# A change to a kernel

A Trainium2 kernel in raw Bass. Each change is traced through the code before it is run; then its result is given, and at the end why.

## The inputs

From the reference program:

~~~python
D_MODEL = 1024
BATCH = 1
SEQ = 512
DEPTH = 1
DEC_BATCH = 8
DEC_SEQ = 4
PAST_LEN = 2048
PAGE_SIZE = 128
HEAD_DIM = 64
D_ATT = D_MODEL
N_ATT_HEADS = D_ATT // HEAD_DIM
D_SSM = D_MODEL
N_SSM_HEADS = D_SSM // HEAD_DIM
N_SSM_GROUPS = 2
D_STATE = 128
CONV_WIDTH = 4
CONV_DIM = D_SSM + 2 * N_SSM_GROUPS * D_STATE
SSD_CHUNK = 128
D_MIX = D_ATT + D_SSM
DILATED_CONFIGS = ((128, 1), (512, 4), (2048, 16))
MAX_WINDOW = 2048
ATT_BLOCK = 128
PEER_HEADS = 8
PEER_NKEYS = 128
PEER_EXPERTS = PEER_NKEYS * PEER_NKEYS
PEER_TOPK = 16
PEER_DKEY = 256
PEER_BLOCK = 128
LN_EPS = 1e-5
RMS_EPS = 1e-5
ALPHA = (2 * DEPTH) ** 0.25
BETA = (8 * DEPTH) ** -0.25
Q_OFF = 0
K_OFF = D_ATT
V_OFF = 2 * D_ATT
Z_OFF = 3 * D_ATT
XBC_OFF = Z_OFF + D_SSM
DT_OFF = XBC_OFF + CONV_DIM
N_IN = DT_OFF + N_SSM_HEADS
kernel_name = 'hybrid_ssd_dilated_peer_step'
~~~

The reference program's inputs, by name, type and shape:

~~~text
x_prompt: float32 [1, 512, 1024]
x_sample: float32 [8, 4, 1024]
cache_k: float32 [1, 8, 2048, 16, 64]
cache_v: float32 [1, 8, 2048, 16, 64]
state_conv: float32 [1, 8, 3, 1536]
state_ssm: float32 [1, 8, 16, 64, 128]
w_in: float32 [1, 1024, 5648]
conv_w: float32 [1, 1536, 4]
conv_b: float32 [1, 1536]
dt_bias: float32 [1, 16]
a_log: float32 [1, 16]
d_skip: float32 [1, 16]
ssm_norm_g: float32 [1, 1024]
w_out: float32 [1, 2048, 1024]
ln1_g: float32 [1, 1024]
ln1_b: float32 [1, 1024]
peer_wq: float32 [1, 1024, 2048]
peer_keys: float32 [1, 2, 128, 128]
peer_u: float32 [1, 16384, 1024]
peer_v: float32 [1, 16384, 1024]
ln2_g: float32 [1, 1024]
ln2_b: float32 [1, 1024]
~~~

## The kernel

This version passes the check below. Parts that the changes do not touch are left out, as marked.

~~~python
import math
from contextlib import ExitStack
import numpy as np
import concourse.bass as bass
from concourse import mybir
F32 = mybir.dt.float32
U32 = mybir.dt.uint32
F32R = mybir.dt.float32r
I32 = mybir.dt.int32
ALU = mybir.AluOpType
ACT = mybir.ActivationFunctionType
AX = mybir.AxisListType
P = 128
D = 1024
DC = D // P
SEQ, NB, NT = 512, 8, 4
NS = NB * NT
TOK = SEQ + NS
HALF = TOK // 2
QT = SEQ // P
TILES = QT + 1
H, E = 16, 64
GR, N = 2, 128
# ... lines 24 to 41 left out
FOLD = P // NS
RING = 8
SLOTS_S = SLOTS // FOLD
def rows(i):
    return P if i < QT else NS
# ... lines 47 to 61 left out
def constants():
# ... lines 63 to 73 left out
    same = (l // NT == i // NT) & (l < NS) & (i < NS)
# ... lines 75 to 77 left out
    cols = {
        "fold": np.tile(np.eye(NS, dtype=np.float32), (FOLD, 1)),
# ... lines 80 to 99 left out
        self.sem, self.base, self.n = sem, 0, 0
# ... lines 101 to 104 left out
    def wait(self, eng):
        eng.wait_ge(self.sem, self.base + self.n)
    def enter(self, i, per):
        self.outer, self.per = self.base + self.n, per
# ... lines 109 to 112 left out
def layer(nc, t):
    ctx = ExitStack()
    with ctx:
        def sem(name):
            return ctx.enter_context(nc.semaphore(name))
# ... lines 118 to 125 left out
        with nc.sbuf_tensor("arena", [P, 206 * KW], F32) as arena:
# ... lines 127 to 133 left out
        def cut(at, *dims):
            n = int(np.prod(dims))
            assert at * KW + n <= 206 * KW, (at, dims)
            return shaped(arena[:, int(at * KW):int(at * KW) + n], dims)
# ... lines 138 to 142 left out
        def const(name):
            at, w = CONST_AT[name]
            return consts[:, at:at + w]
        ident, ones = const("ident"), const("ones")
# ... lines 147 to 149 left out
        mixT = cut(84, 16, TOK)
# ... lines 151 to 174 left out
        dtb, alog, dskip = small(60, H), small(76, H), small(92, H)
# ... lines 176 to 179 left out
        eacs, wend, etot = small(456, H), small(472, H), small(488, H)
# ... lines 181 to 184 left out
        bank = ctx.enter_context(nc.psum_tensor("bank", [P, 8, 512], F32))
# ... lines 186 to 208 left out
        def copy_cache(sp, side, x):
            src, dst = (("cache_k", "o_ks"), ("cache_vall", "o_vsall"))[side]
            cutout = lambda ap, lo: ap.rearrange("b s d -> b (s d)")[:, bass.ds(x * CHUNK + lo, CHUNK)]\
                .rearrange("b (s n) -> s b n", n=PIECE)
            sp.dma_start(cutout(t[dst], 0), cutout(t[src], NT * D)).then_inc(copied, 16)
# ... lines 214 to 232 left out
        def act_project(act):
            for c in range(DC):
                act.wait_ge(x_in[c // 4], 16)
                act.copy(xs[0][:, c, 0:TOK], xraw[:, c]).then_inc(x_hi, 1)
            act.wait_ge(dtw_in, 32)
            act.copy(dtw[0], dtw_raw).then_inc(x_hi, 1)
            def hi(x, s, free):
                act.wait_ge(w_raw[s], x * 16 + 16)
                act.wait_ge(*free)
                act.copy(ws[0][:, s], wraw[:, s]).then_inc(w_hi, 1)
# ... lines 243 to 302 left out
        def dve_project(dve):
# ... lines 304 to 320 left out
            with dve.Fori(0, VG // 2) as x:
                for n in range(2 * TILES):
                    s, i = n // TILES, n % TILES
                    dve.wait_ge(rows_ready, x * 10 + (n + 1))
                    dve.tensor_copy(vz[0:rows(i), i, bass.ds(x * 512 + s * 256, 256)], bank[0:rows(i), 4 + n % 2, 0:2 * P]).then_inc(rows_kept, 1)
        after = {}
# ... lines 327 to 391 left out
        def sp_states(sp):
# ... lines 393 to 397 left out
            sp.wait_ge(rows_kept, 4 * TILES + 2)
# ... lines 399 to 419 left out
        def sp_attend(sp):
            sp.wait_ge(rows_ready, VG * TILES)
# ... lines 422 to 442 left out
            sp.wait_ge(rows_kept, VG * TILES + 2)
# ... lines 444 to 456 left out
        def pool_qdiag0(pool):
            pool.wait_ge(rows_ready, VG * TILES)
# ... lines 459 to 462 left out
        def pe_attend(pe):
            pe.wait_ge(feat_kept, FT + 2)
            pe.wait_ge(rows_kept, VG * TILES + 2)
# ... lines 466 to 565 left out
        def dve_attend(dve):
            def bias(n):
# ... lines 568 to 574 left out
                dve.scalar_tensor_tensor(sst[:, n % 3, 0:k], bank[:, n % 2, 0:k], E ** -0.5, bst[:, h % 2, SEQ - k:SEQ],
                                         ALU.mult, ALU.add).then_inc(s_free, 1)
                dve.wait_ge(s_free, n + 1)
                dve.tensor_reduce(nmax[:, n % 4:n % 4 + 1], sst[:, n % 3, 0:k], AX.X, ALU.max, negate=True).then_inc(max_ready, 1)
            def norm(n):
                k = (n % QT + 1) * P
                dve.wait_ge(exp_done, n + 1)
                dve_chain(dve.reciprocal(rden[:, n % 4:n % 4 + 1], den[:, n % 4:n % 4 + 1]))
                dve_chain.wait(dve)
                dve.tensor_scalar(sst[:, n % 3, 0:k], sst[:, n % 3, 0:k], rden[:, n % 4:n % 4 + 1], None, ALU.mult).then_inc(scaled, 1)
            def place_q(b):
                if b >= 2:
                    dve.wait_ge(k_used, 4 * (b - 1))
                for r in range(2):
                    dve.tensor_copy(by_chunk(qflat[b % 2][E * r:E * r + E], r),
                                    qk[E * r:E * r + E, 0:DC, SEQ + b * NT:SEQ + (b + 1) * NT].rearrange("p (g c) n -> p g c n", g=2)).then_inc(qd_ready, 1)
            def dec_bias(b):
# ... lines 592 to 597 left out
                dve.scalar_tensor_tensor(sdec[:, KEYS:KALL], bank[:, 6, NEWK:NEWK + NS], E ** -0.5, sbias[:, own:own + NS],
                                         ALU.mult, ALU.add).then_inc(d_biased, 1)
                dve.wait_ge(d_biased, b + 1)
                dve.tensor_reduce(dmax, sdec, AX.X, ALU.max, negate=True).then_inc(d_max, 1)
            def dec_norm(b):
# ... lines 603 to 605 left out
                dve.tensor_scalar(sdec, sdec, drec, None, ALU.mult).then_inc(d_scaled, 1)
# ... lines 607 to 637 left out
        def act_attend(act):
# ... lines 639 to 643 left out
            def keep(n):
# ... lines 645 to 648 left out
                act.copy(ptst[:, n % 2, 0:k], bank[:, 2 + n % 2, 0:k]).then_inc(pt_kept, 1)
            def out(h):
                r = slice(E * (h % 2), E * (h % 2) + E)
                act.wait_ge(pv_done, QT * (h + 1))
                act.copy(mixT[r, h // 2, 0:SEQ], bank[r, 4, :]).then_inc(att_kept, 1)
# ... lines 654 to 656 left out
            def dec_kept(b, second):
                act.wait_ge(d_turned, 2 * b + 1 + second)
                if not second:
                    if b:
                        act.wait_ge(d_pv, b)
                    act.copy(ptdec[:, 0:4], bank[:, 7, :].rearrange("p (k n) -> p k n", n=P)).then_inc(d_kept, 1)
                else:
                    act_chain(act.copy(ptdec[:, 4:KB], bank[:, 7, 0:(KB - 4) * P].rearrange("p (k n) -> p k n", n=P)))
                    act.copy(ptnew[0:NS], bank[0:NS, 7, 3 * P:4 * P]).then_inc(d_kept, 1)
            act.wait_ge(ks_turned, 1)
            act.copy(ksam.rearrange("p (b n) -> p b n", b=2), bank[0:NS, 5:7, :]).then_inc(ks_kept, 1)
# ... lines 668 to 681 left out
        class Events:
            def __init__(self, sem, names):
                self.sem, self.counts, n = sem, {}, 0
                for i in range(TILES):
# ... lines 686 to 689 left out
            def count_done(self, i, name, instruction):
                self.seen += 1
                assert self.counts[i, name] == self.seen, (i, name)
                instruction.then_inc(self.sem, 1)
            def wait(self, eng, i, name):
                eng.wait_ge(self.sem, self.counts[i, name])
# ... lines 696 to 710 stand in the diff
        hn_stored = [sem(f"hn_stored{s}") for s in range(2)]
        xtok, btok = cut(10, D), cut(18, GR, N)
        xdt, xw = cut(20, D), cut(24, D)
        hT = cut(28, 2, D)
        yb, yu = cut(36, D), cut(40, D)
        esb, xsb, msb = cut(153, 2, 4, P), cut(157, 2, 4, P), cut(161, 2, 4, P)
        cbs = cut(165, GR, P)
        normg, zs = cut(166, D), cut(170, D)
        yo = cut(174, D)
        h0, hn = cut(179, 2, D), cut(187, 2, D)
        cm = cut(195, GR, NB, NS)
        bm = cut(197, NB, GR * N)
        ssq = stat[:, 0:2]
        rstd = stat[:, 2:4]
        def per_head(v, r, heads=H):
            return v.unsqueeze(2).to_broadcast([r, heads, E])
        def by_head(a, r):
            return a[0:r].rearrange("p (h e) -> p h e", e=E)
        def two_banks(b, r):
            return bank[0:r, b:b + 2, :].rearrange("p b (h e) -> p (b h) e", e=E)
        def sp_ssd(sp):
# ... lines 732 to 747 stand in the diff
            dve_ssd.wait(act, QT, f"hn{b}")
            act.dma_start(t["o_hs"][b], hn[:, b % 2]).then_inc(hn_stored[b % 2], 16)
        def pool_ssd_run(pool):
            pool.wait_ge(d_out, D_DONE)
            pool.wait_ge(att_kept, H)
            pool.wait_ge(dve_chain.sem, after["dA"])
            pool.memset(hT[:, 0], 0.0).then_inc(zeroed, 1)
            for i in range(TILES):
                r, sfx = rows(i), "" if i < QT else "_s"
                if i == QT:
                    pool_ssd.count_done(i, "dam", pool.tensor_tensor(
                        dAm[0:r].rearrange("p (b h) -> p b h", h=H), dA[0:r, i].unsqueeze(1).to_broadcast([r, NB, H]),
                        const("seqrow")[0:r].unsqueeze(2).to_broadcast([r, NB, H]), ALU.mult))
                    for g in range(GR):
                        pool_ssd.count_done(i, f"cmask{g}", pool.tensor_tensor(
                            cm[:, g], xc[:, 10 + g, SEQ:].unsqueeze(1).to_broadcast([P, NB, NS]),
                            const("seqcol").rearrange("p (b n) -> p b n", n=NS), ALU.mult))
                for q in heads4:
                    if q >= 2:
                        pe_ssd.wait(pool, i, f"seg{q - 2}")
                    elif i > 0:
                        pe_ssd.wait(pool, i - 1, f"seg{q + 2}")
# ... lines 770 to 775 stand in the diff
            for i in range(TILES):
                r, sfx, c0 = rows(i), "" if i < QT else "_s", i * P
                def seg(q):
                    pool_ssd.wait(pe, i, f"X{q}")
                    if q >= 2:
                        act_ssd.wait(pe, i, f"E{q - 2}")
                    o = bank[0:r, 4 + q % 2, 0:4 * r].rearrange("p (h n) -> p h n", n=r)
                    pe.matmul(o, ones[0:r, 0:r], xsb[0:r, q % 2, :, 0:r], start=True, stop=False)
                    pe.matmul(o, const("ntri" + sfx)[0:r, 0:r], dA[0:r, i, 4 * q:4 * q + 4].unsqueeze(2).to_broadcast([r, 4, r]),
                              start=False, stop=False)
                    pe_ssd.count_done(i, f"seg{q}", pe.matmul(o, ident[0:r, 0:r],
                                  const("hide" + sfx)[0:r, 0:r].unsqueeze(1).to_broadcast([r, 4, r]), start=False, stop=True))
                def intra(q):
                    dve_ssd.wait(pe, i, f"M{q}")
                    for k in range(4):
                        h = 4 * q + k
# ... lines 792 to 803 stand in the diff
                for c in range(8):
                    pe.transpose(bank[0:r, c // 4, (c % 4) * P:(c % 4 + 1) * P], xc[:, c, c0:c0 + r], ident)
                for g in range(GR):
                    mm = pe.transpose(bank[0:r, 2, g * N:(g + 1) * N], xc[:, 8 + g, c0:c0 + r], ident)
                pe_ssd.count_done(i, "x_turned", mm)
                if i == 0:
                    pe.wait_ge(dve_chain.sem, after["dA"])
                pe.matmul(bank[0:r, 3, 0:H], const("tri" + sfx)[0:r, 0:r], dA[0:r, i], start=True, stop=True)
                end = ones if i < QT else const("same_s")
                mm = pe.matmul(bank[0:r, 3, H:2 * H], end[0:r, 0:r], dA[0:r, i], start=True, stop=True)
                if i == QT:
                    pool_ssd.wait(pe, i, "dam")
                    mm = pe.matmul(bank[:, 3, 2 * H:2 * H + NB * H], ones[0:r, :], dAm[0:r], start=True, stop=True)
                pe_ssd.count_done(i, "sums", mm)
                act_ssd.wait(pe, i, "b_kept")
                for g in range(GR):
                    mm = pe.matmul(bank[0:r, 2, g * r:(g + 1) * r], xc[:, 8 + g, c0:c0 + r], xc[:, 10 + g, c0:c0 + r],
                                   start=True, stop=True)
                pe_ssd.count_done(i, "cb", mm)
# ... lines 823 to 830 stand in the diff
                        pe.wait_ge(zeroed, 5)
                    else:
                        dve_ssd.wait(pe, i - 1, "hn")
                    for g in range(GR):
                        mm = pe.matmul(bank[:, g, :], xc[:, 10 + g, c0:c0 + r], hT[:, i % 2, g * 512:(g + 1) * 512], start=True, stop=True)
                    pe_ssd.count_done(i, "inter", mm)
# ... lines 837 to 839 left out
                seg(3)
                intra(2)
                intra(3)
                if i < QT:
                    act_ssd.wait(pe, i, "E3")
# ... lines 845 to 870 stand in the diff
                    pe_ssd.wait(act, i - 1, "state")
                act_ssd.count_done(i, "x_kept", act.copy(xtok[0:r].rearrange("p (b n) -> p b n", b=2), bank[0:r, 0:2, :]))
                act_ssd.count_done(i, "b_kept", act.copy(btok[0:r], bank[0:r, 2, 0:GR * N].rearrange("p (g n) -> p g n", n=N)))
                pe_ssd.wait(act, i, "sums")
                act_ssd.count_done(i, "eacs", act.activation(eacs[0:r], bank[0:r, 3, 0:H], ACT.Exp))
                if i < QT:
                    act_ssd.count_done(i, "etot", act.activation(etot, bank[:, 3, H:2 * H], ACT.Exp))
                else:
# ... lines 879 to 887 stand in the diff
                    pe_ssd.wait(act, i, f"seg{q}")
                    if q >= 2:
                        dve_ssd.wait(act, i, f"M{q - 2}")
                    act_ssd.count_done(i, f"E{q}", act.activation(
# ... lines 892 to 897 stand in the diff
                for g in range(GR):
                    act_ssd.count_done(i, f"sq{g}", act.activation(yu[0:r, g * 512:(g + 1) * 512], yb[0:r, g * 512:(g + 1) * 512], ACT.Square,
                                                               accum_out=ssq[0:r, g:g + 1]))
                dve_ssd.wait(act, i, "var")
# ... lines 902 to 908 stand in the diff
            for i in range(TILES):
                r = rows(i)
                pe_ssd.wait(dve, i, "sums")
                act_ssd.wait(dve, i, "etot")
                dve_chain(dve.tensor_copy(tmpa[0:r, 0], bank[0:r, 3, 0:H]))
                dve_chain.wait(dve)
                if i:
                    act_ssd.wait(dve, i - 1, "wexp")
                dve_ssd.count_done(i, "wdiff", dve.tensor_tensor(wsum[0:r], bank[0:r, 3, H:2 * H], tmpa[0:r, 0], ALU.subtract))
                act_ssd.wait(dve, i, "x_kept")
                dve_ssd.count_done(i, "xdt", dve.tensor_tensor(by_head(xdt, r), by_head(xtok, r), per_head(dt[0:r, i], r), ALU.mult))
                act_ssd.wait(dve, i, "wexp")
                dve_ssd.wait(dve, i, "xdt")
                dve_ssd.count_done(i, "xw", dve.tensor_tensor(by_head(xw, r), by_head(xdt, r), per_head(wend[0:r], r), ALU.mult))
# ... lines 923 to 926 left out
                act_ssd.wait(dve, i, "cb_kept")
                for q in heads4:
                    act_ssd.wait(dve, i, f"E{q}")
                    if q >= 2:
                        pe_ssd.wait(dve, i, f"y{q - 2}")
                    elif i:
                        pe_ssd.wait(dve, i - 1, f"y{q + 2}")
                    dve_ssd.count_done(i, f"M{q}", dve.tensor_tensor(
                        msb[0:r, q % 2, :, 0:r], esb[0:r, q % 2, :, 0:r], cbs[0:r, q // 2, 0:r].unsqueeze(1).to_broadcast([r, 4, r]), ALU.mult))
                if i < QT:
                    if i == 0:
                        dve.wait_ge(zeroed, 5)
                    else:
                        dve_ssd.wait(dve, i - 1, "hn")
                        pe_ssd.wait(dve, i - 1, "inter")
                    dve_ssd.count_done(i, "hd", dve.tensor_tensor(by_head(hT[:, (i + 1) % 2], P), by_head(hT[:, i % 2], P), per_head(etot, P), ALU.mult))
# ... lines 943 to 949 stand in the diff
                            dve.wait_ge(hn_stored[b % 2], 16 * (b // 2))
                        dve_ssd.count_done(i, f"hd{b}", dve.tensor_tensor(by_head(hn[:, b % 2], P), by_head(h0[:, b % 2], P),
                                                                      per_head(decs[:, b * H:(b + 1) * H], P), ALU.mult))
# ... lines 953 to 969 stand in the diff
                dve_ssd.count_done(i, "u", dve.tensor_tensor(yb[0:r], yb[0:r], zs[0:r], ALU.mult))
                act_ssd.wait(dve, i, "sq1")
                dve_ssd.count_done(i, "var", dve.tensor_scalar(rstd[0:r], ssq[0:r], 1.0 / 512, EPS, ALU.mult, ALU.add))
                act_ssd.wait(dve, i, "root")
                dve_ssd.count_done(i, "rstd", dve.reciprocal(rstd[0:r], rstd[0:r]))
                dve_ssd.wait(dve, i, "rstd")
                if i:
                    act_ssd.wait(dve, i, "out_kept")
                for g in range(GR):
                    c = slice(g * 512, (g + 1) * 512)
                    dve_ssd.count_done(i, f"n{g}", dve.scalar_tensor_tensor(yo[0:r, c], yb[0:r, c], rstd[0:r, g:g + 1], normg[0:r, c], ALU.mult, ALU.mult))
# ... lines 981 to 993 stand in the diff
        def layer_norm(dve, n, i, dst, work, g, b, product, loaded):
            r, s, step = rows(i), n % 2, ln_step
            x, residual = work[0:r, s], loaded()
            step(dve.scalar_tensor_tensor(x.rearrange("p (b n) -> p b n", b=2), residual.rearrange("p (b n) -> p b n", b=2), ALPHA,
                                          product, ALU.mult, ALU.add))
            lnm["sum", n] = step.base + step.n
            step.wait(dve)
            for k in range(2):
                step(dve.bn_stats(bst6[0:r, s, 6 * k:6 * k + 6], x[:, k * 512:(k + 1) * 512]))
            step.wait(dve)
            step(dve.bn_aggr(mv[0:r, s], bst6[0:r, s]))
            step.wait(dve)
            step(dve.tensor_scalar(mv[0:r, s, 1:2], mv[0:r, s, 1:2], EPS, None, ALU.add))
            lnm["var", n] = step.base + step.n
            dve.wait_ge(ln_root, n + 1)
            step(dve.reciprocal(mv[0:r, s, 1:2], mv[0:r, s, 1:2]))
            step.wait(dve)
            step(dve.tensor_scalar(x, x, mv[0:r, s, 0:1], mv[0:r, s, 1:2], ALU.subtract, ALU.mult))
            step.wait(dve)
            step(dve.tensor_tensor(x, x, g[0:r], ALU.mult))
            step.wait(dve)
            step(dve.tensor_tensor(dst, x, b[0:r], ALU.add))
            lnm["out", n] = step.base + step.n
        def act_root(act, n, i):
# ... lines 1018 to 1052 stand in the diff
                if c % 4 == 3:
# ... lines 1054 to 1083 stand in the diff
        QF = 2 * PH
        qT, skT = cut(66, 2, TOK), cut(74, 2, P)
        uraw = [overlay(at, DC, P) for at in (75, 79, 159, 163)]
        us = overlay(84, 4, DC, P, kind=F32R), overlay(50, 4, DC, P, kind=F32R)
        u_in, u_hi, u_lo = [sem(f"u_in{s}") for s in range(4)], sem("u_hi"), sem("u_lo")
        sall = cut(10, TILES, QF, PK)
        skT_in = sem("skT_in")
        q_ready, q_kept, s_ready, s_kept = (sem(n) for n in ("q_ready", "q_kept", "s_ready", "s_kept"))
        sall_zeroed = sem("sall_zeroed")
        def sp_query(sp):
# ... lines 1094 to 1096 left out
            for x in (5, 6, 12, 13, 14, 15):
                copy_cache(sp, 1, x)
# ... lines 1099 to 1102 left out
        def hi_of(act, s, q):
            act.wait_ge(u_in[s], q * 16 + 16)
            act.copy(us[0][:, s], uraw[s]).then_inc(u_hi, 1)
        def pool_query(pool):
            pool.wait_ge(mixed, TILES)
# ... lines 1108 to 1116 left out
        def pe_query(pe):
            pe.wait_ge(h_lo, 2 * TILES)
            pe.wait_ge(skT_in, 16)
            pe.wait_ge(ln_step.sem, lnm["out", QT])
# ... lines 1121 to 1142 left out
        def act_query(act):
            act.sem_inc(q_kept, 2)
            act.wait_ge(mixed, TILES)
            for s in range(4):
                hi_of(act, s, 0)
            with act.Fori(0, QF // 4) as k:
                for s in range(4):
# ... lines 1150 to 1152 left out
                    act.copy(qT[:, s % 2].rearrange("p (h n) -> p h n", h=2), bank[:, 2 * (s % 2):2 * (s % 2) + 2, 0:HALF]).then_inc(q_kept, 1)
                    hi_of(act, s, k + 1)
        def dve_query(dve):
            dve.sem_inc(s_kept, 4)
            dve.wait_ge(sall_zeroed, 1)
            with dve.Fori(0, QF // 4) as k:
                for s in range(4):
# ... lines 1160 to 1163 left out
                    dve.tensor_copy(sall[0:NS, QT, bass.ds(f, 1)].rearrange("p o n -> p (o n)"), bank[0:NS, 5 + 2 * (s % 2), 0:P]).then_inc(s_kept, 1)
# ... lines 1165 to 1205 left out
            def tile(scores, exps, kept):
                step(dve.tensor_copy(sc, scores))
                step.wait(dve)
                top16(lambda f: sc[:, f], PK, lambda f, k: sv[:, f, K8 * k:K8 * k + K8], lambda f, k: su[:, f, K8 * k:K8 * k + K8], QF)
                step.wait(dve)
                step(dve.tensor_copy(si, su))
                v = sv.rearrange("p (h s) k -> p h s k", s=2)
                step(dve.tensor_tensor(cand, v[:, :, 0].unsqueeze(3).to_broadcast([P, PH, TOPK, TOPK]),
                                       v[:, :, 1].unsqueeze(2).to_broadcast([P, PH, TOPK, TOPK]), ALU.add))
                step.wait(dve)
                flat = cand.rearrange("p h a b -> p h (a b)")
                top16(lambda f: flat[:, f], TOPK * TOPK, lambda f, k: cv[:, f, K8 * k:K8 * k + K8],
                      lambda f, k: cu[:, f, K8 * k:K8 * k + K8], PH)
                step.wait(dve)
                step(dve.tensor_scalar(ca, cu, 4, None, ALU.logical_shift_right))
                step(dve.tensor_scalar(cb_, cu, 15, None, ALU.bitwise_and))
                step.wait(dve)
                step(dve.tensor_copy(caf[:, 0], ca))
                step(dve.tensor_copy(caf[:, 1], cb_))
                step(dve.tensor_tensor(cv2, cv, cv[:, :, 0:1].to_broadcast([P, PH, TOPK]), ALU.subtract))
                shifted = step.n
                step.wait(dve)
                if kept is not None:
                    dve.wait_ge(ch_turned, kept)
                iv = si.rearrange("p (h s) k -> p h s k", s=2)
                for side in range(2):
                    step(dve.tensor_tensor(hot, caf[:, side].unsqueeze(3).to_broadcast([P, PH, TOPK, TOPK]),
                                           const("iota")[:, 0:TOPK].unsqueeze(1).unsqueeze(1).to_broadcast([P, PH, TOPK, TOPK]), ALU.is_equal))
                    step.wait(dve)
                    step(dve.tensor_tensor(hot, hot, iv[:, :, side].unsqueeze(2).to_broadcast([P, PH, TOPK, TOPK]), ALU.mult))
                    step.wait(dve)
                    step(dve.tensor_reduce(chosen[:, side].rearrange("p (h k) -> p h k", k=TOPK), hot, AX.X, ALU.add))
                    step.wait(dve)
                dve.wait_ge(gate_exp, exps)
                step(dve.tensor_reduce(hsum, cv2, AX.X, ALU.add))
                step.wait(dve)
                step(dve.reciprocal(hrec, hsum))
                step.wait(dve)
                step(dve.tensor_tensor(chosen[:, 2].rearrange("p (h k) -> p h k", k=TOPK), cv2,
                                       hrec.unsqueeze(2).to_broadcast([P, PH, TOPK]), ALU.mult))
                step.wait(dve)
                return shifted
# ... lines 1248 to 1331 left out
        def act_up(act):
# ... lines 1333 to 1350 left out
            with act.Fori(0, DT) as i:
                block(i + 2, i * PER_TILE + after["shifted"])
                act.wait_ge(ch_turned, i + 2)
                act.copy(slotT[:, :, bass.ds(i * P, P)], bank[:, 6, 0:3 * P].rearrange("p (j n) -> p j n", j=3)).then_inc(ch_kept, 1)
            act.wait_ge(topk.sem, after["sparse"])
            for g in range(FOLD):
                for dst, src in ((rowsS, rows4), (gateS, gate4)):
                    act.dma_start(dst[g * NS:(g + 1) * NS], src[0:NS, g * SLOTS_S:(g + 1) * SLOTS_S]).then_inc(folded, 16)
# ... lines 1359 to 1413 left out
        def dot(dve, r, turn, h, w, j):
            dve.wait_ge(row_in[r], turn * 16 + 16)
            dve.scalar_tensor_tensor(gring[r], gring[r], 1.0, h, ALU.mult, ALU.mult, accum_out=w[:, bass.ds(j, 1)]).then_inc(row_done, 1)
        def weighted_row(dve, r, turn, acc, w, j, g):
            dve.wait_ge(row_in[r], turn * 16 + 16)
            dve.wait_ge(row_done, g)
            dve.scalar_tensor_tensor(acc, gring[r], w[:, bass.ds(j, 1)], acc, ALU.mult, ALU.add).then_inc(row_done, 1)
# ... lines 1421 to 1492 left out
        def act_values(act):
            for s in range(4):
                act.wait_ge(a_stored[s], 16 * (GROUPS + 1))
            def pair(x):
                for j in range(8):
# ... lines 1498 to 1500 left out
                    act.copy(vs[0][:, j], vraw[:, k]).then_inc(v_hi, 1)
                    act.wait_ge(weighted, x * 8 + (j + 9))
                    act.copy(ga[0][:, j], prod[j % 2]).then_inc(ga_hi, 1)
# ... lines 1504 to 1530 left out
        def dve_values(dve):
# ... lines 1532 to 1540 left out
            def pair(x, row):
                for j in range(8):
# ... lines 1543 to 1548 left out
                    dve.tensor_tensor(prod[j % 2].rearrange("p (s n) -> p s n", n=SLAB),
                                      agrp[par][:, k].rearrange("p (s n) -> p s n", n=SLAB),
                                      ggrp[par].rearrange("p (s a n) -> p s a n", a=GRP, n=SLAB)[:, :, k], ALU.mult).then_inc(weighted, 1)
# ... lines 1552 to 1559 left out
            def gate_rows(n, w, gates):
                dve.wait_ge(w_gelu, n)
                dve.tensor_tensor(w, w, gates, ALU.mult).then_inc(w_ready, 1)
# ... lines 1563 to 1580 left out
        def sp_final(sp):
# ... lines 1582 to 1584 left out
            for n, i in enumerate(LAST):
                sp.wait_ge(ln_step.sem, lnm["out", TILES + n])
                s = (TILES + n) % 2
                sp.dma_start(t["o_y"][i * P:i * P + rows(i)], yres[0:rows(i), s]).then_inc(y_stored[s], 16)
# ... lines 1589 to 1595 left out
        def dve_final(dve):
            dve.wait_ge(ln2_in, 32)
            for n, i in enumerate(LAST):
                def loaded(n=n, i=i):
                    if i == DT:
                        dve.wait_ge(row_done, 2 * UROWS)
                    elif i == QT:
                        dve.wait_ge(unfolded, 1)
                    else:
                        dve.wait_ge(vp_done, PK + 8)
                    if n >= 2:
                        dve.wait_ge(y_stored[(TILES + n) % 2], 16 * (n // 2))
                    return h1[0:rows(i), i]
# ... lines 1609 to 1658 left out
            pe_up(pe)
            pe_values(pe)
            pe_final(pe)
        @block.sync
        def _(sp):
            sp_project(sp)
# ... lines 1665 to 1672 stand in the diff
            sp_final(sp)
            sp.wait_ge(stored, stores[0])
def lay_out(a):
    f = {k: np.asarray(v) for k, v in a.items()}
    tok = np.concatenate([f["x_prompt"].reshape(SEQ, D), f["x_sample"].reshape(NS, D)], 0)
    w = f["w_in"][0]
    blocks = lambda m: m.reshape(DC, P, m.shape[1] // P, P).transpose(2, 1, 0, 3)
    qkv_z = np.concatenate([w[:, 4 * D:4 * D + XF * P], w[:, 0:2 * D], w[:, 2 * D:4 * D]], 1)
    across = lambda v: np.broadcast_to(v[None, :], (P, v.shape[0]))
    perseq = lambda m, n: m.transpose(2, 0, 1).reshape(n, P, -1).transpose(1, 0, 2)
    ins = {
# ... lines 1684 to 1686 left out
        "w_in": blocks(qkv_z),
# ... lines 1688 to 1734 left out
~~~

## The check

Each version is built for the chip and then run in the instruction-level simulator with its race detector on. The run must end, and the outputs must be finite and agree with the reference within bounds. A version can fail by a data race, a semaphore race, a deadlock, NaN or inf, wrong values, a read of memory that it has not written, or a refusal by the build. The simulator fills memory that was never written with NaN and refuses most reads of bytes that still belong to an earlier tile.

## Change 1, to the kernel above

~~~diff
--- before.py
+++ after.py
@@ -696,15 +696,15 @@
         heads4 = range(4)
         seqs = range(NB)
         pe_ssd = Events(sem("pe_ssd"), lambda i:
-            ["x_turned", "sums", "cb", "seg0", "seg1"] + (["out_turned"] if i else []) + (["inter"] if i < QT else []) +
-            ["y0", "seg2", "y1", "seg3", "y2", "y3"] + (["state"] if i < QT else [f"state{b}" for b in seqs] + ["last_turned"]))
+            ["x_turned", "sums", "cb", "seg0", "seg1"] + (["out_turned"] if 0 < i < QT else []) + (["inter"] if i < QT else []) +
+            ["y0", "seg2", "y1", "seg3", "y2", "y3"] + (["state"] if i < QT else ["out_turned"] + [f"state{b}" for b in seqs] + ["last_turned"]))
         act_ssd = Events(sem("act_ssd"), lambda i:
-            ["x_kept", "b_kept", "eacs", "etot", "cb_kept"] + (["out_kept"] if i else []) + ["wexp", "E0", "E1", "E2", "E3", "zsilu", "sq0", "sq1", "root"] +
-            (["last_kept"] if i == QT else []))
+            ["x_kept", "b_kept", "eacs", "etot", "cb_kept"] + (["out_kept"] if 0 < i < QT else []) + ["wexp", "E0", "E1", "E2", "E3", "zsilu"] +
+            (["out_kept"] if i == QT else []) + ["sq0", "sq1", "root"] + (["last_kept"] if i == QT else []))
         dve_ssd = Events(sem("dve_ssd"), lambda i:
             ["wdiff", "xdt", "xw"] + (["bmask"] if i == QT else []) + ["M0", "M1", "M2", "M3"] +
-            ([x for b in seqs for x in (f"hd{b}", f"hn{b}")] if i == QT else ["hd", "hn"]) +
-            ["t_inter", "y_add", "xD", "y_full", "u", "var", "rstd", "n0", "n1"])
+            (["xD", "y_add"] + [x for b in seqs for x in (f"hd{b}", f"hn{b}")] + ["t_inter"] if i == QT else ["hd", "hn", "t_inter", "y_add", "xD"]) +
+            ["y_full", "u", "var", "rstd", "n0", "n1"])
         pool_ssd = Events(sem("pool_ssd"), lambda i: (["dam", "cmask0", "cmask1"] if i == QT else []) + ["X0", "X1", "X2", "X3"])
         normg_in = sem("normg_in")
         h0_in = [sem(f"h0_in{s}") for s in range(2)]
@@ -732,16 +732,12 @@
             sp.wait_ge(d_out, D_DONE)
             sp.wait_ge(att_kept, H)
             sp.dma_start(normg, t["ssm_norm_g"]).then_inc(normg_in, 16)
-            for b in seqs:
-                if b >= 2:
-                    pe_ssd.wait(sp, QT, f"state{b - 2}")
-                    dve_ssd.wait(sp, QT, f"hd{b - 2}")
-                sp.dma_start(h0[:, b % 2], t["state_ssm"][b]).then_inc(h0_in[b % 2], 16)
-                if b == 1:
-                    for x in range(11, 16):
-                        copy_cache(sp, 0, x)
-                    for x in range(5):
-                        copy_cache(sp, 1, x)
+            for b in range(2):
+                sp.dma_start(h0[:, b], t["state_ssm"][b]).then_inc(h0_in[b], 16)
+            for x in range(11, 16):
+                copy_cache(sp, 0, x)
+            for x in range(5):
+                copy_cache(sp, 1, x)
             dve_ssd.wait(sp, QT - 1, "hn")
             store(sp, t["o_hp"], hT[:, QT % 2])
         def act_store_states(act, b):
@@ -770,6 +766,24 @@
                     pool_ssd.count_done(i, f"X{q}", pool.tensor_tensor(
                         xsb[0:r, q % 2, :, 0:r], const("tri" + sfx)[0:r, 0:r].unsqueeze(1).to_broadcast([r, 4, r]),
                         dA[0:r, i, 4 * q:4 * q + 4].unsqueeze(2).to_broadcast([r, 4, r]), ALU.mult))
+        def turn_out(pe, n, b0):
+            dve_ssd.wait(pe, n, "n1")
+            for c in range(8):
+                mm = pe.transpose(bank[:, b0 + c // 4, (c % 4) * P:(c % 4) * P + rows(n)], yo[0:rows(n), c * P:(c + 1) * P],
+                                  ident[0:rows(n), 0:rows(n)])
+            return mm
+        def pe_state(pe, b):
+            pe.wait_ge(h0_in[b % 2], 16 * (b // 2 + 1))
+            if b:
+                dve_ssd.wait(pe, QT, f"hn{b - 1}")
+            else:
+                act_ssd.wait(pe, QT, "out_kept")
+                dve_ssd.wait(pe, QT, "y_add")
+            for g in range(GR):
+                pe.matmul(bank[0:NS, 6 + g, :], cm[:, g, b], h0[:, b % 2, g * 512:(g + 1) * 512], start=(b == 0), stop=(b == NB - 1))
+                mm = pe.matmul(bank[:, 4 + g, :], bm[0:NS, b, g * N:(g + 1) * N], xw[0:NS, g * 512:(g + 1) * 512],
+                               start=True, stop=True)
+            pe_ssd.count_done(QT, f"state{b}", mm)
         def pe_ssd_run(pe):
             pe.wait_ge(d_out, D_DONE)
             pe.wait_ge(silu_done, XF + 1)
@@ -792,12 +806,6 @@
                         mm = pe.matmul(bank[0:r, 6 + h // 8, (h % 8) * E:(h % 8 + 1) * E], msb[0:r, q % 2, k, 0:r],
                                        xdt[0:r, h * E:(h + 1) * E], start=True, stop=True)
                     pe_ssd.count_done(i, f"y{q}", mm)
-                def turn_out(n):
-                    dve_ssd.wait(pe, n, "n1")
-                    for c in range(8):
-                        mm = pe.transpose(bank[:, c // 4, (c % 4) * P:(c % 4) * P + rows(n)], yo[0:rows(n), c * P:(c + 1) * P],
-                                          ident[0:rows(n), 0:rows(n)])
-                    return mm
                 if i:
                     dve_ssd.wait(pe, i - 1, "y_add")
                     act_ssd.wait(pe, i - 1, "cb_kept")
@@ -823,8 +831,8 @@
                 seg(0)
                 seg(1)
                 act_ssd.wait(pe, i, "x_kept")
-                if i:
-                    pe_ssd.count_done(i, "out_turned", turn_out(i - 1))
+                if 0 < i < QT:
+                    pe_ssd.count_done(i, "out_turned", turn_out(pe, i - 1, 0))
                     act_ssd.wait(pe, i, "out_kept")
                 if i < QT:
                     if i == 0:
@@ -845,26 +853,14 @@
                     for g in range(GR):
                         mm = pe.matmul(bank[:, 4 + g, :], btok[:, g], xw[:, g * 512:(g + 1) * 512], start=True, stop=True)
                     pe_ssd.count_done(i, "state", mm)
-                else:
-                    act_ssd.wait(pe, i, "E3")
-                    for b in seqs:
-                        pe.wait_ge(h0_in[b % 2], 16 * (b // 2 + 1))
-                        if b:
-                            dve_ssd.wait(pe, i, f"hn{b - 1}")
-                        for g in range(GR):
-                            pe.matmul(bank[0:r, g, :], cm[:, g, b], h0[:, b % 2, g * 512:(g + 1) * 512], start=(b == 0), stop=(b == NB - 1))
-                            mm = pe.matmul(bank[:, 4 + g, :], bm[0:r, b, g * N:(g + 1) * N], xw[0:r, g * 512:(g + 1) * 512],
-                                           start=True, stop=True)
-                        pe_ssd.count_done(i, f"state{b}", mm)
-                    pe_ssd.count_done(i, "last_turned", turn_out(QT))
+        def keep_out(act, i, n, name, b0):
+            act_ssd.count_done(i, name, act.copy(
+                mixT[:, 8:16, n * P:n * P + rows(n)].rearrange("p (b c) n -> p b c n", b=2),
+                bank[:, b0:b0 + 2, :].rearrange("p b (c n) -> p b c n", n=P)[:, :, :, 0:rows(n)]))
         def act_ssd_run(act):
             act.wait_ge(d_out, D_DONE)
             for i in range(TILES):
                 r = rows(i)
-                def keep_out(n, name):
-                    act_ssd.count_done(i, name, act.copy(
-                        mixT[:, 8:16, n * P:n * P + rows(n)].rearrange("p (b c) n -> p b c n", b=2),
-                        bank[:, 0:2, :].rearrange("p b (c n) -> p b c n", n=P)[:, :, :, 0:rows(n)]))
                 pe_ssd.wait(act, i, "x_turned")
                 if i:
                     dve_ssd.wait(act, i - 1, "xD")
@@ -879,9 +875,9 @@
                     act_ssd.count_done(i, "etot", act.activation(decs, bank[:, 3, 2 * H:2 * H + NB * H], ACT.Exp))
                 pe_ssd.wait(act, i, "cb")
                 act_ssd.count_done(i, "cb_kept", act.copy(cbs[0:r, :, 0:r], bank[0:r, 2, 0:GR * r].rearrange("p (g n) -> p g n", n=r)))
-                if i:
+                if 0 < i < QT:
                     pe_ssd.wait(act, i, "out_turned")
-                    keep_out(i - 1, "out_kept")
+                    keep_out(act, i, i - 1, "out_kept", 0)
                 dve_ssd.wait(act, i, "wdiff")
                 act_ssd.count_done(i, "wexp", act.activation(wend[0:r], wsum[0:r], ACT.Exp))
                 for q in heads4:
@@ -892,6 +888,8 @@
                         esb[0:r, q % 2, :, 0:r], bank[0:r, 4 + q % 2, 0:4 * r].rearrange("p (h n) -> p h n", n=r), ACT.Exp))
                 act_ssd.count_done(i, "zsilu", act.activation(zs[0:r], vz[0:r, i, D:2 * D], ACT.Silu))
                 if i == QT:
+                    pe_ssd.wait(act, i, "out_turned")
+                    keep_out(act, i, i - 1, "out_kept", 4)
                     for b in seqs:
                         act_store_states(act, b)
                 dve_ssd.wait(act, i, "u")
@@ -902,7 +900,7 @@
                 act_ssd.count_done(i, "root", act.activation(rstd[0:r], rstd[0:r], ACT.Sqrt))
                 if i == QT:
                     pe_ssd.wait(act, i, "last_turned")
-                    keep_out(QT, "last_kept")
+                    keep_out(act, i, QT, "last_kept", 4)
         def dve_ssd_run(dve):
             dve.wait_ge(normg_in, 16)
             dve.wait_ge(consts_in, 96)
@@ -943,7 +941,18 @@
                     pe_ssd.wait(dve, i, "state")
                     dve_ssd.wait(dve, i, "hd")
                     dve_ssd.count_done(i, "hn", dve.tensor_tensor(by_head(hT[:, (i + 1) % 2], P), by_head(hT[:, (i + 1) % 2], P), two_banks(4, P), ALU.add))
-                else:
+                def skip():
+                    dve_ssd.count_done(i, "xD", dve.tensor_tensor(by_head(yu, r), by_head(xtok, r), per_head(dskip[0:r], r), ALU.mult))
+                def inter(b0):
+                    dve_ssd.count_done(i, "t_inter", dve.tensor_tensor(by_head(yb, r), two_banks(b0, r), per_head(eacs[0:r], r), ALU.mult))
+                    dve_ssd.wait(dve, i, "t_inter")
+                if i:
+                    act_ssd.wait(dve, i - 1, "sq1")
+                if i == QT:
+                    skip()
+                    dve_ssd.wait(dve, i, "xD")
+                    pe_ssd.wait(dve, i, "y3")
+                    dve_ssd.count_done(i, "y_add", dve.tensor_tensor(by_head(yu, r), by_head(yu, r), two_banks(6, r), ALU.add))
                     for b in seqs:
                         dve.wait_ge(h0_in[b % 2], 16 * (b // 2 + 1))
                         if b >= 2:
@@ -953,17 +962,14 @@
                         pe_ssd.wait(dve, i, f"state{b}")
                         dve_ssd.wait(dve, i, f"hd{b}")
                         dve_ssd.count_done(i, f"hn{b}", dve.tensor_tensor(by_head(hn[:, b % 2], P), by_head(hn[:, b % 2], P), two_banks(4, P), ALU.add))
-                pe_ssd.wait(dve, i, "inter" if i < QT else f"state{NB - 1}")
-                if i:
-                    act_ssd.wait(dve, i - 1, "sq1")
-                dve_ssd.count_done(i, "t_inter", dve.tensor_tensor(by_head(yb, r), two_banks(0, r), per_head(eacs[0:r], r), ALU.mult))
-                dve_ssd.wait(dve, i, "t_inter")
-                pe_ssd.wait(dve, i, "y3")
-                dve_ssd.count_done(i, "y_add", dve.tensor_tensor(by_head(yb, r), by_head(yb, r), two_banks(6, r), ALU.add))
-                if i:
-                    act_ssd.wait(dve, i - 1, "sq1")
-                dve_ssd.count_done(i, "xD", dve.tensor_tensor(by_head(yu, r), by_head(xtok, r), per_head(dskip[0:r], r), ALU.mult))
-                dve_ssd.wait(dve, i, "xD")
+                    inter(6)
+                else:
+                    pe_ssd.wait(dve, i, "inter")
+                    inter(0)
+                    pe_ssd.wait(dve, i, "y3")
+                    dve_ssd.count_done(i, "y_add", dve.tensor_tensor(by_head(yb, r), by_head(yb, r), two_banks(6, r), ALU.add))
+                    skip()
+                    dve_ssd.wait(dve, i, "xD")
                 dve_ssd.count_done(i, "y_full", dve.tensor_tensor(yb[0:r], yb[0:r], yu[0:r], ALU.add))
                 dve_ssd.wait(dve, i, "y_full")
                 act_ssd.wait(dve, i, "zsilu")
@@ -981,13 +987,16 @@
         def sp_dump5(sp):
             for s in range(2):
                 sp.wait_ge(hn_stored[s], 16 * (NB // 2))
-        wout = cut(10, 16, D)
+        wring = [cut(44 + 4 * g, D) for g in range(7)] + [cut(32, D)]
+        fsb = cut(14, D)
         h1 = cut(186, TILES, D)
         hh = overlay(169, DC, TOK, kind=F32R), overlay(142, DC, TOK, kind=F32R)
         xres, lng, lnb, hpre = cut(118, 2, D), cut(126, D), cut(130, D), cut(134, 2, D)
         bst6, mv = small(784, 2, 12), small(808, 2, 2)
         LN = 8
-        wout_in, ln_in, xres_in = [sem(f"wout_in{g}") for g in range(4)], sem("ln_in"), [sem(f"xres_in{s}") for s in range(2)]
+        w_in, w_used = [sem(f"wout_in{g}") for g in range(8)], sem("w_used")
+        ln_in, xres_in, fold_in = sem("ln_in"), [sem(f"xres_in{s}") for s in range(2)], sem("fold_in")
+        ORDER = (0, 1, 2, QT, 3)
         mixed, ln_step, ln_root = sem("mixed"), Steps(sem("ln_step")), sem("ln_root")
         h_turned, h_hi, h_lo = sem("h_turned"), sem("h_hi"), sem("h_lo")
         lnm = {}
@@ -1018,35 +1027,108 @@
             act.wait_ge(ln_step.sem, lnm["var", n])
             act.activation(mv[0:rows(i), n % 2, 1:2], mv[0:rows(i), n % 2, 1:2], ACT.Sqrt).then_inc(ln_root, 1)
         def sp_out(sp):
-            act_ssd.wait(sp, QT, "last_kept")
-            for g in range(4):
-                sp.dma_start(wout[:, 4 * g:4 * g + 4], t["w_out"][:, 4 * g:4 * g + 4]).then_inc(wout_in[g], 16)
+            act_ssd.wait(sp, QT - 1, "zsilu")
+            pe_ssd.wait(sp, QT - 1, "inter")
+            def weights(v):
+                u = v - 8
+                if u == 15:
+                    sp.wait_ge(mixed, 2)
+                elif u >= 0:
+                    sp.wait_ge(w_used, u + 1 if u < 15 else 15 + 4 * ((u - 16) // 4 + 1))
+                sp.dma_start(wring[v % 8], t["w_out"][:, v % 16]).then_inc(w_in[v % 8], 16)
+            def residual(n):
+                i = ORDER[n]
+                if n >= 2:
+                    sp.wait_ge(ln_step.sem, lnm["sum", n - 2])
+                sp.dma_start(xres[0:rows(i), n % 2], t["x"][i * P:i * P + rows(i)]).then_inc(xres_in[n % 2], 16)
+            for v in range(8):
+                weights(v)
+            pe_ssd.wait(sp, QT, "cb")
+            pool_ssd.wait(sp, QT, "cmask1")
             sp.dma_start(lng, t["ln1_g"]).then_inc(ln_in, 16)
             sp.dma_start(lnb, t["ln1_b"]).then_inc(ln_in, 16)
-            for i in range(TILES):
-                if i >= 2:
-                    sp.wait_ge(ln_step.sem, lnm["sum", i - 2])
-                sp.dma_start(xres[0:rows(i), i % 2], t["x"][i * P:i * P + rows(i)]).then_inc(xres_in[i % 2], 16)
-                copy_cache(sp, 1, 7 + i)
+            residual(0)
+            residual(1)
+            for c in range(16):
+                weights(c + 8)
+                b = c - 2 + 2
+                if 2 <= b < NB:
+                    pe_ssd.wait(sp, QT, f"state{b - 2}")
+                    dve_ssd.wait(sp, QT, f"hd{b - 2}")
+                    sp.dma_start(h0[:, b % 2], t["state_ssm"][b]).then_inc(h0_in[b % 2], 16)
+                if c % 3 == 2:
+                    copy_cache(sp, 1, 7 + c // 3)
+            residual(2)
+            residual(3)
+            for c in range(24, 48):
+                weights(c)
+            residual(4)
         def pe_out(pe):
-            act_ssd.wait(pe, QT, "last_kept")
-            for i in range(TILES):
-                if i >= 2:
-                    pe.wait_ge(ln_step.sem, lnm["sum", i - 2])
+            def use(v):
+                pe.wait_ge(w_in[v % 8], 16 * (v // 8 + 1))
+                return wring[v % 8]
+            def tile(i, c, w):
                 for half in range(2):
-                    for c in range(16):
-                        if i == 0 and half == 0 and c % 4 == 0:
-                            pe.wait_ge(wout_in[c // 4], 16)
-                        mm = pe.matmul(bank[0:rows(i), 2 * (i % 2) + half, :], mixT[:, c, i * P:i * P + rows(i)],
-                                       wout[:, c, half * 512:(half + 1) * 512], start=(c == 0), stop=(c == 15))
-                mm.then_inc(mixed, 1)
-                if i:
-                    turn_h(pe, i - 1)
-            turn_h(pe, QT)
-        def turn_h(pe, i):
-            pe.wait_ge(ln_step.sem, lnm["out", i])
-            if i:
-                pe.wait_ge(h_lo, 2 * i)
+                    mm = pe.matmul(bank[:, 2 * (i % 2) + half, :], mixT[:, c, i * P:(i + 1) * P], w[:, half * 512:(half + 1) * 512],
+                                   start=(c == 0), stop=(c == 15))
+                return mm
+            for c in range(16):
+                if c == 8:
+                    act_ssd.wait(pe, 2, "out_kept")
+                w = use(c)
+                for i in range(2):
+                    mm = tile(i, c, w)
+                    if c == 15:
+                        mm.then_inc(mixed, 1)
+                if c < 15:
+                    mm.then_inc(w_used, 1)
+                if c == 1:
+                    pe_ssd.count_done(QT, "out_turned", turn_out(pe, QT - 1, 4))
+                if 2 <= c < 2 + NB:
+                    pe_state(pe, c - 2)
+                if c == 14:
+                    pe_ssd.count_done(QT, "last_turned", turn_out(pe, QT, 4))
+            for c in range(16):
+                if c == 0:
+                    pe.wait_ge(ln_step.sem, lnm["sum", 0])
+                if c == 8:
+                    act_ssd.wait(pe, 3, "out_kept")
+                mm = tile(2, c, use(16 + c))
+                if c == 15:
+                    mm.then_inc(mixed, 1)
+                if c % 4 == 3:
+                    if c == 3:
+                        act_ssd.wait(pe, QT, "last_kept")
+                    for half in range(2):
+                        for j in range(4):
+                            mm = pe.matmul(bank[32 * j:32 * j + 32, 6 + half, :], mixT[:, c - 3 + j, SEQ:],
+                                           wring[(c - 3 + j) % 8][:, half * 512:(half + 1) * 512], start=(c == 3), stop=(c == 15))
+                    mm.then_inc(w_used, 4)
+                if c == 6:
+                    turn_h(pe, 0)
+                if c == 10:
+                    turn_h(pe, 1)
+            for c in range(16):
+                if c == 0:
+                    pe.wait_ge(ln_step.sem, lnm["sum", 1])
+                    act_ssd.wait(pe, QT, "out_kept")
+                if c == 2:
+                    pe.wait_ge(fold_in, 1)
+                    for half in range(2):
+                        mm = pe.matmul(bank[0:NS, 6 + half, :], const("fold"), fsb[:, half * 512:(half + 1) * 512], start=True, stop=True)
+                    mm.then_inc(mixed, 1)
+                mm = tile(3, c, use(32 + c))
+                mm.then_inc(mixed, 1) if c == 15 else mm.then_inc(w_used, 1)
+                if c == 7:
+                    turn_h(pe, 2)
+                if c == 13:
+                    turn_h(pe, 3)
+            turn_h(pe, 4)
+        def turn_h(pe, n):
+            i = ORDER[n]
+            pe.wait_ge(ln_step.sem, lnm["out", n])
+            if n:
+                pe.wait_ge(h_lo, 2 * n)
             for c in range(DC):
                 mm = pe.transpose(bank[:, 4 + c // 4, (c % 4) * P:(c % 4) * P + rows(i)], h1[0:rows(i), i, c * P:(c + 1) * P],
                                   ident[0:rows(i), 0:rows(i)])
@@ -1054,30 +1136,44 @@
                     mm.then_inc(h_turned, 1)
         def turned_h(i, k):
             return bank[:, 4 + k, :].rearrange("p (c n) -> p c n", n=P)[:, :, 0:rows(i)]
-        def low_h(dve, i):
+        def low_h(dve, n):
+            i = ORDER[n]
             for k in range(2):
-                dve.wait_ge(h_hi, 2 * i + k + 1)
+                dve.wait_ge(h_hi, 2 * n + k + 1)
                 hi, lo = (x[:, 4 * k:4 * k + 4, i * P:i * P + rows(i)] for x in hh)
                 dve.tensor_tensor(lo, turned_h(i, k), hi.bitcast(F32), ALU.subtract).then_inc(h_lo, 1)
         def dve_out(dve):
             dve.wait_ge(ln_in, 32)
             act_ssd.wait(dve, QT, "last_kept")
-            for i in range(TILES):
-                def loaded(i=i):
-                    dve.wait_ge(xres_in[i % 2], 16 * (i // 2 + 1))
-                    dve.wait_ge(mixed, i + 1)
-                    return xres[0:rows(i), i % 2]
-                layer_norm(dve, i, i, h1[0:rows(i), i], hpre, lng, lnb, bank[0:rows(i), 2 * (i % 2):2 * (i % 2) + 2, :], loaded)
-                if i:
-                    low_h(dve, i - 1)
-            low_h(dve, QT)
+            for s in range(2):
+                dve.wait_ge(hn_stored[s], 16 * (NB // 2))
+            def norm(n):
+                i = ORDER[n]
+                def loaded():
+                    dve.wait_ge(xres_in[n % 2], 16 * (n // 2 + 1))
+                    dve.wait_ge(mixed, n + 1)
+                    return xres[0:rows(i), n % 2]
+                b0 = 6 if i == QT else 2 * (i % 2)
+                layer_norm(dve, n, i, h1[0:rows(i), i], hpre, lng, lnb, bank[0:rows(i), b0:b0 + 2, :], loaded)
+            norm(0)
+            norm(1)
+            low_h(dve, 0)
+            low_h(dve, 1)
+            norm(2)
+            norm(3)
+            low_h(dve, 2)
+            low_h(dve, 3)
+            norm(4)
+            low_h(dve, 4)
         def act_out(act):
-            for i in range(TILES):
-                act_root(act, i, i)
+            for n, i in enumerate(ORDER):
+                if n == 2:
+                    act.wait_ge(w_used, 15 + 16)
+                    act.copy(fsb.rearrange("p (b n) -> p b n", b=2), bank[:, 6:8, :]).then_inc(fold_in, 1)
+                act_root(act, n, i)
                 for k in range(2):
-                    act.wait_ge(h_turned, 2 * i + k + 1)
+                    act.wait_ge(h_turned, 2 * n + k + 1)
                     act.copy(hh[0][:, 4 * k:4 * k + 4, i * P:i * P + rows(i)], turned_h(i, k)).then_inc(h_hi, 1)
-            act.wait_ge(ln_step.sem, lnm["out", QT])
             for g in range(1, FOLD):
                 act.dma_start(h1[g * NS:(g + 1) * NS, QT], h1[0:NS, QT]).then_inc(h_folded, 16)
         h_folded = sem("h_folded")
@@ -1665,8 +1761,8 @@
             sp_states(sp)
             sp_attend(sp)
             sp_ssd(sp)
+            sp_out(sp)
             sp_dump5(sp)
-            sp_out(sp)
             sp_query(sp)
             sp_up(sp)
             sp_values(sp)
~~~

### Trace

1. Hunks in order.
- Event lists: at QT (=4) `out_turned` and `out_kept` move later; DVE at QT becomes `xD, y_add, hd/hn…, t_inter`.
- `sp_ssd`: only b=0,1 of h0 load here.
- `turn_out` moves out of the loop and takes a bank, and `pe_state` becomes a function; the products of `cm` with `h0` accumulate in banks 6,7, transposes at QT go through 4,5.
- `act_ssd_run`: `keep_out` takes a bank, and its QT call follows `zsilu`.
- `dve_ssd_run`: at QT xD and y_add go into `yu`, and `inter(6)` follows the states.
- `wout` becomes `wring` (eight 4 KiB slots at 44..72 and 32..36) plus `fsb` at 14..18; semaphores `w_in`, `w_used`, `fold_in`; `ORDER`.
- `sp_out`, `pe_out`, `dve_out`, `act_out` are rewritten; `sp_out` precedes `sp_dump5`.

2. Event lists against `count_done`, which asserts order. PE at QT: y3, then `pe_out` c=1 out_turned, c=2..9 state0..7, c=14 last_turned; the list agrees. ACT at QT: zsilu, out_kept, sq0, sq1, root, last_kept; agrees. DVE at QT: M3, xD, y_add, hd0/hn0..hn7, t_inter, y_full; for i<QT hd, hn, t_inter, y_add, xD. Both agree.

3. Does `wring` overwrite live data? Slot 7 at 32..36 is `hT[:, 1]`, since hT is at 28..36. At i=3 PE `inter` and DVE `hd` read hT[:,1]. The SP queue has already waited for DVE `hn` of QT-1 in `sp_ssd`, and `sp_out` waits for PE `inter`. Slots 44..72: vz's cut is left out, but five 8 KiB tiles ending at mixT's 84 would begin at 44. Then tiles 0..3 hold z up to 76, and `act_ssd.wait(sp, QT - 1, "zsilu")` follows their reads. Tile 4, read by the last zsilu, lies above 72. V readers finish by `att_kept` and `d_out`. The `store` helper is left out.

4. Banks 0..3 when pass 1 starts. Their QT readers are x_kept, b_kept, eacs, etot, cb_kept on ACT, and the bank-3 reads up to wdiff on DVE. PE's `intra(3)` waits for M3; DVE reached M3 after wdiff and after waiting for cb_kept and E3. All the reads are behind it, so removing the E3 wait leaves no gap.

5. Banks 4,5 at QT. `turn_out(pe, QT - 1, 4)` follows M3, hence E3's read. state0 waits for out_kept; state b waits for hn{b-1}. last_turned waits for n1, which follows hn7. `turn_h(0)` at pass 2 c=6 follows the last_kept wait at c=3. No pair is left loose.

6. state0 waits for DVE y_add, so y is read before the `start=(b == 0)` matmul overwrites it. No other matmul touches 6,7 until state7, so the open group survives the other matmuls. t_inter reads after state7. The fold begins only after last_kept, which follows t_inter.

7. DVE at QT: y_add reads `yu` after waiting for xD; y_full reads yb and yu after the t_inter wait, whose count also covers y_add. The sq1 wait for i-1 stands before both yu and yb are rewritten. The arithmetic is the same sum.

8. Could h0 loading deadlock with the weights? SP at c=2 needs w_used 3 for weights(10); PE raises it at c=2 before state0. SP then waits for state0 and hd0 and loads b=2. PE c=3 needs only v=3, then state1 with the already loaded b=1. state2 at c=4 needs b=2, loaded. state7 at c=9 needs b=7, which SP loads at c=7 after w_used 8, raised by PE c=7. ACT's out_kept needs only PE c=1, fed by weights 0 and 1. It runs through.

9. Ring counts. Pass 1 gives w_used 15; v=23 (u=15) reuses slot 7 of v=15 and waits for mixed 2, raised by tile 1's c=15. Pass 2 raises by 4 at c=3,7,11,15: 19, 23, 27, 31. v=24..27 wait 19, v=28..31 wait 23, v=32..35 wait 27, v=36..39 wait 31. Each group follows the fold that read the slots. Pass 3: v=40..43 wait 35, reached at c=3; v=44..47 wait 39, reached at c=7. Never early, always reachable.

10. Fold arithmetic. At c=3 quadrant j takes chunk j, then 4+j, 8+j, 12+j, with `start=(c == 3)` on its own quadrant. The Trainium skill's PSUM page makes zero regions per bank and quadrant, and the TensorE page gives output starts 0/32/64/96 as column tiles, so 96 is a legal position. All 128 partitions of both banks are written before `fsb` is copied at w_used 31. `const("fold")`, four stacked identities, sums the four parts into rows 0..31. That matmul overwrites bank 6 after `fold_in`.

11. Order of the norms: 0, 1, 2, QT, 3. mixed runs 1,2 (pass 1), 3 (tile 2), 4 (fold), 5 (tile 3). Banks are 0, 2, 0, 6, 2. Pass 2 waits for sum 0 and pass 3 for sum 1 before reuse. Residual n uses slot n%2 and waits for sum n-2.

12. Hang among norms? ACT n=1 root follows h_hi of n=0, needing `turn_h(0)` at c=6 and out 0: met. `turn_h(1)` needs out 1 and h_lo 2: low_h(0) follows norm(1). norm(3)'s root needs ACT past n=2, hence `turn_h(2)` at pass 3 c=7, needing out 2 and h_lo 4: low_h(1) precedes norm(2). `turn_h(3)` needs out 3 and low_h(2); norm(4) follows low_h(3), fed at c=13; residual(4) needs sum 2. No cycle.

13. mixT readiness: tiles 0,1 wait at c=8 for out_kept of i=2; tile 2 for i=3; tile 3 for QT; samples for last_kept. Each covers its columns.

14. Overlays. lng, lnb and xres at 118..134 load after PE cb and pool cmask1 of QT; both are readers of xc, whose cut is left out. h1 at 186..206 covers the end of h0, hn, cm, bm: DVE waits for last_kept and for `hn_stored` 64 on both. hh writes follow last_kept. Later sall and us writers wait for mixed 5, after the last ring and fsb reads; lines 1108 to 1116 are left out. The h1 fold DMA lost its direct wait, but ACT has consumed h_turned of n=4, behind out 4.

15. Every suspicion followed reached a closing line. The riskiest new access is the reuse of banks 6,7 for the state output, closed by `dve_ssd.wait(pe, QT, "y_add")`. What remains is unseen: the store helper, vz and xc placement, and possible reuse of the names `w_in`, `w_used`. The forecast is a pass.

Verdict before the run: it passes the check (chance of passing: 77 in 100).

### Result

The version passed the check. It also gave the right result on a Trainium2 chip.

## Why change 1 passed

A near version failed with a data race:

~~~text
RaceCondition: Single-core race (core 0)
WRITE(arena) without proper synchronization with prior op WRITE(arena) that updates wout_in7 to 96, but this WRITE only waited on wout_in7 >= 80. Both are SDMA packets (numbered per (queue, engine) ring, over the whole run, in the order their producers registered them): prior is packets on HWDGE queue of SP (qSPDynamicHW) engines 0,1,2,3,4,5,6,7,8,9,10,11,12,13,14,15 (#263 on engine 0); current is packets on HWDGE queue of SP (qSPDynamicHW) engines 0,1,2,3,4,5,6,7,8,9,10,11,12,13,14,15 (#265 on engine 0): same ring (engine 0), but no packet from #263 up to (not including) #265 carries DMB or W [cut]
[cut]
~~~

From that version to this one:

~~~diff
--- before.py
+++ after.py
@@ -988,5 +988,5 @@
             for s in range(2):
                 sp.wait_ge(hn_stored[s], 16 * (NB // 2))
-        wring = cut(44, 8, D)
+        wring = [cut(44 + 4 * g, D) for g in range(7)] + [cut(32, D)]
         fsb = cut(14, D)
         h1 = cut(186, TILES, D)
@@ -1029,4 +1029,5 @@
         def sp_out(sp):
             act_ssd.wait(sp, QT - 1, "zsilu")
+            pe_ssd.wait(sp, QT - 1, "inter")
             def weights(v):
                 u = v - 8
@@ -1035,5 +1036,5 @@
                 elif u >= 0:
                     sp.wait_ge(w_used, u + 1 if u < 15 else 15 + 4 * ((u - 16) // 4 + 1))
-                sp.dma_start(wring[:, v % 8], t["w_out"][:, v % 16]).then_inc(w_in[v % 8], 16)
+                sp.dma_start(wring[v % 8], t["w_out"][:, v % 16]).then_inc(w_in[v % 8], 16)
             def residual(n):
                 i = ORDER[n]
@@ -1066,5 +1067,5 @@
             def use(v):
                 pe.wait_ge(w_in[v % 8], 16 * (v // 8 + 1))
-                return wring[:, v % 8]
+                return wring[v % 8]
             def tile(i, c, w):
                 for half in range(2):
@@ -1102,5 +1103,5 @@
                         for j in range(4):
                             mm = pe.matmul(bank[32 * j:32 * j + 32, 6 + half, :], mixT[:, c - 3 + j, SEQ:],
-                                           wring[:, (c - 3 + j) % 8, half * 512:(half + 1) * 512], start=(c == 3), stop=(c == 15))
+                                           wring[(c - 3 + j) % 8][:, half * 512:(half + 1) * 512], start=(c == 3), stop=(c == 15))
                     mm.then_inc(w_used, 4)
                 if c == 6:
~~~

The ring's slots are filled by SP, and nothing in `sp_out` or `sp_dump5` makes SP wait for the last fills (v=40 to 47) or for PE's reads of them. A later SP write to those bytes with no further wait before it is therefore unordered. `[cut(44 + 4 * g, D) for g in range(7)] + [cut(32, D)]` keeps slots 0 to 6 in 44..72 and slot 7 in 32..36. The next phase's raw buffers start higher: `skT` at 74..75 and `uraw[0]` at 75..79. The other new owners, `sall` (10..50), `us[1]` (50..66) and `qT` (from 66), are written by compute engines: `act_query` and `pool_query` wait for `mixed` 5, and `dve_query` waits for `sall_zeroed`, whose raise is left out.

The near version had `cut(44, 8, D)`, so slot 7 was 72..76. The message's 96 is the sixth fill on `wout_in7`, v=47. SP reached 80 only indirectly: `weights(47)` waits for `w_used` 39, which PE raises after `use(39)` waited for 80. The second write is likely the `skT` load, possibly `uraw[0]`; the message does not name it. The deciding rule is in the message and the DMA page: one queue does not order two DMAs that write the same bytes; a completion wait does.

Slot 7's new bytes are `hT[:, 1]`, last read at i=3. The `hn` wait in `sp_ssd` and the added `pe_ssd.wait(sp, QT - 1, "inter")` cover those reads.

The trace in hindsight. The forecast was right. Step 3 came nearest: it tested the ring against earlier owners and closed slot 7 correctly on `hT[:, 1]`. Step 14 looked at later owners, but only "Later sall and us writers"; the SP-loaded `skT` and `uraw[0]`, where the near version most likely broke, were never compared with the ring. Step 15's riskiest access, banks 6,7, is not what the near run broke on. The `w_used` counts of step 9 and the norm chain of step 12 recount correctly. Step 3's placing of vz rested on a left-out line, and step 14 partly on lines 1108 to 1116. The pass shows that the placement of vz and xc and the names `w_in` and `w_used` did no harm in this build.

To carry over. When a DMA ring moves onto arena bytes that a later phase reuses, compare every slot with the buffers the same queue loads next, and look for a wait that covers the ring's last fill and its readers.
